# A change to a kernel

A Trainium2 kernel in raw Bass. Each change is traced through the code before it is run; then its result is given, and at the end why.

## The inputs

From the reference program:

~~~python
D_MODEL = 1024
BATCH = 1
SEQ = 256
DEPTH = 1
PLE_DIM = 256
HEAD_DIM = 64
D_MIX = D_MODEL
SB_HEADS = D_MIX // 2 // HEAD_DIM
RET_HEADS = D_MIX // 2 // HEAD_DIM
SB_WIDTH = SB_HEADS * HEAD_DIM
RET_WIDTH = RET_HEADS * HEAD_DIM
D_IN = 3 * SB_WIDTH + 4 * RET_WIDTH
Q_BLOCK = 128
RET_CHUNK = 128
ROPE_BASE = 10000.0
N_EXPERTS = 32
TOP_K = 4
D_EXPERT = D_MODEL
SWIGLU_LIMIT = 7.0
SWIGLU_ALPHA = 1.702
MOE_BLOCK = 128
EPS = 1e-6
DEPTH_2 = 2
CHUNK = 64
N_MIXERS = 2
N_LAYERS_A = (DEPTH_2 + 1) // 2
N_LAYERS_B = DEPTH_2 // 2
SGU_BLOCK = 128
SGU_WIDTH = 2 * D_MODEL
SGU_GROUPS = 16
SGU_GROUP_DIM = SGU_WIDTH // SGU_GROUPS
RWKV_HEAD_DIM = 64
RWKV_HEADS = D_MODEL // RWKV_HEAD_DIM
DECAY_LORA = 64
AAA_LORA = 64
MV_LORA = 32
GATE_LORA = 128
FFN_HIDDEN = 4 * D_MODEL
RMS_EPS = 1e-6
LN_EPS = 1e-5
GN_EPS = 64e-5
_drawn_inputs = setup_inputs
def setup_inputs(seed=0):
    out = dict(first_inputs(seed))
    for name, value in second_inputs(seed + 1).items():
        if name != "x":
            out[name + "_2"] = value
    return out
def setup_inputs(seed=0):
    import zlib
    import numpy as np
    out = dict(_drawn_inputs(seed))
    spreads = {}
    factors = {'sb_q_gain': 3.634,
     'sb_k_gain': 2.885,
     'b_up_gate': 5.627,
     'b_down': 6.476,
     'g_ple_norm': 8.0,
     'sgu_b_in_2': 6.988,
     'sgu_ln_g_2': 5.258,
     'sgu_ln_b_2': 8.0,
     'rwkv_w_lora_a_2': 8.0,
     'rwkv_w_lora_b_2': 8.0,
     'rwkv_a0_2': 7.311,
     'rwkv_k_k_2': 29.043,
     'rwkv_k_a_2': 5.419,
     'rwkv_ln_g_2': 6.317,
     'rwkv_ln_b_2': 28.106}
    for name, (base, spread) in spreads.items():
        noise = np.random.default_rng([zlib.crc32(name.encode()), seed]).standard_normal(out[name].shape)
        drawn = base * np.exp(spread * noise) if base else spread * noise
        out[name] = __import__('jax').numpy.asarray(drawn.astype(out[name].dtype))
    for name, factor in factors.items():
        out[name] = (out[name] * factor).astype(out[name].dtype)
    return out
~~~

## The kernel

This version passes the check below. Parts that the changes do not touch are left out, as marked.

~~~python
from contextlib import ExitStack
import numpy as np
import concourse.bass as bass
from concourse import mybir
F32 = mybir.dt.float32
F32R = mybir.dt.float32r
BF16 = mybir.dt.bfloat16
I32 = mybir.dt.int32
U32 = mybir.dt.uint32
ALU = mybir.AluOpType
ACT = mybir.ActivationFunctionType
AX = mybir.AxisListType
P = 128
T = 256
TC = T // P
D = 1024
KC = D // P
# ... lines 18 to 25 left out
CAP = 64
# ... lines 27 to 31 left out
RING = FRONT + 3
# ... lines 33 to 59 left out
        self.sem, self.n = sem, 0
# ... lines 61 to 64 left out
class Core:
    def __init__(self, nc, dram, out, ctx):
# ... lines 67 to 75 left out
        self.xT = ctx.enter_context(nc.sbuf_tensor("xT", [P, KC, T], F32))
# ... lines 77 to 79 left out
        self.stat = ctx.enter_context(nc.sbuf_tensor("stat", [P, 8], F32))
        self.banks = ctx.enter_context(nc.psum_tensor("banks", [P, 8, BANK], F32))
        self.dve_chain = Chain(ctx.enter_context(nc.semaphore("dve_chain")))
        self.act_chain = Chain(ctx.enter_context(nc.semaphore("act_chain")))
        self.root = ctx.enter_context(nc.sbuf_tensor("root", [P, 2, RH], F32))
    def dve_rstd(self, dve, ins, var, work=None):
        v, chain, n = self.nc.vector, self.dve_chain, var.shape[1]
# ... lines 87 to 96 left out
        def sb(name, shape, dt=F32):
            return es.enter_context(self.nc.sbuf_tensor(name, shape, dt))
        def sem(name):
            self.expert_semaphores.append(self.nc.alloc_semaphore(name))
            return self.expert_semaphores[-1]
# ... lines 102 to 106 left out
        self.number = sb("number", [P, BLOCKS * 2 * CAP])
# ... lines 108 to 117 left out
    def load_up(self, sp, e, q, slot=None, landed=None):
        sp.dma_start(slot or self.slot(UP_SLOT[q]), self.dram["w_up"][bass.ds(e * P, P), q * SLOT:(q + 1) * SLOT]).then_inc(
            landed or self.up_in[q], 16)
    def load_down(self, sp, e, h, slot=None, landed=None):
# ... lines 122 to 137 left out
    def semaphore(self, name):
# ... lines 139 to 145 left out
    def col(self, name, c=0, n=1):
        at = COLS[name][0] + c
        return self.cols[:, at:at + n]
# ... lines 149 to 153 left out
class Norm:
    def __init__(self, core, es, tag, gain, xn, first_bank=0):
        self.core, self.gain, self.xn, self.b0 = core, gain, xn, first_bank
        self.diagonal = core.semaphore(f"{tag}_diagonal")
        self.turned = core.semaphore(f"{tag}_turned")
        self.by_act = core.semaphore(f"{tag}_by_act")
        self.by_dve = core.semaphore(f"{tag}_by_dve")
    def dve_scales(self, dve, second_squared):
        c, v, chain = self.core, self.core.nc.vector, self.core.dve_chain
# ... lines 163 to 182 left out
    def act_take(self, act):
        c = self.core
        for b in (0, 2):
            act.wait_ge(self.turned, b + 1)
            for k in (2 * b, 2 * b + 1):
                c.nc.scalar.activation(c.xT[:, k, :], self._bank(b)[:, (k % 2) * T:(k % 2 + 1) * T], ACT.Copy,
                                       scale=c.col(self.gain, k)).then_inc(self.by_act, 1)
# ... lines 190 to 196 left out
    def act_high(self, act, high):
        c = self.core
        for k in range(KC):
            act.wait_ge(self.turned, k // 2 + 1)
            c.nc.scalar.activation(high[:, k, :], self._bank(k // 2)[:, (k % 2) * T:(k % 2 + 1) * T], ACT.Copy,
                                   scale=c.col(self.gain, k)).then_inc(self.by_act, 1)
# ... lines 203 to 214 left out
class Turn:
    def __init__(self, core, tag, gain, first_bank):
        self.core, self.gain, self.b0 = core, gain, first_bank
        self.turned = core.semaphore(f"{tag}_turned")
        self.high_done = core.semaphore(f"{tag}_high")
# ... lines 220 to 231 left out
    def act_high(self, act, high, k):
        c = self.core
        act.wait_ge(self.turned, k // 2 + 1)
        c.nc.scalar.activation(high[:, k, :], self._half_bank(k), ACT.Copy,
                               scale=c.col(self.gain, k)).then_inc(self.high_done, 1)
# ... lines 237 to 249 left out
def keep_busy(c, bank, n):
    for i in range(n):
        c.nc.tensor.matmul(c.banks[:, bank, 0:P], c.ident[:, :], c.ident[:, :], start=True, stop=True)
# ... lines 253 to 255 left out
        ins = nc.tensor.matmul(out, lhs[i], rhs[i], start=start and i == 0, stop=stop and i == n - 1)
    return ins
def mixer_stage(c):
# ... lines 259 to 271 left out
    with ExitStack() as es:
        def sb(name, shape, dt=F32):
            return es.enter_context(nc.sbuf_tensor(f"m_{name}", shape, dt))
        def sem(name):
            return c.semaphore(f"m_{name}")
# ... lines 277 to 280 left out
        squares = sb("squares", [P, TC, HW])
# ... lines 282 to 309 left out
        rstd, eps_sq = c.stat[:, 0:TC], c.stat[:, TC:2 * TC]
# ... lines 311 to 341 left out
        with nc.Block() as block:
# ... lines 343 to 385 left out
            def _(pe):
# ... lines 387 to 405 left out
                def scores(bank, keys, queries, p, stop):
                    for cols, rows in ((slice(0, T), slice(0, P)), (slice(T, DIAG), slice(P, T))):
                        for h in (2 * p, 2 * p + 1):
                            ins = nc.tensor.matmul(c.banks[:, bank + h % 2, cols], keys[half(h), p, rows],
                                                   queries[half(h), p, rows.start:T], start=cols.start == 0, stop=stop,
                                                   skip_group_check=True)
                    return ins
                def first(p):
# ... lines 414 to 416 left out
                def second(p):
# ... lines 418 to 421 left out
                    for h in (2 * p, 2 * p + 1):
                        out, s = c.banks[:, Z_B + h % 2, :], soft[:, h, :]
                        nc.tensor.matmul(out[:, P:T], allneg[:, :], s[:, T:DIAG], start=False, stop=False,
                                         skip_group_check=True)
                    for h in (2 * p, 2 * p + 1):
                        out, s = c.banks[:, Z_B + h % 2, :], soft[:, h, :]
                        ins = nc.tensor.matmul(out[:, 0:DIAG], sufsum[:, :], s[:, 0:DIAG], start=False, stop=True,
                                               skip_group_check=True)
                    ins.then_inc(arg_done, 1)
                def values(p):
# ... lines 432 to 439 left out
                    for h in heads:
                        nc.tensor.matmul(out[h][:, P:T], v[h][:, 1, :], w[h][:, T:DIAG], start=True, stop=False,
                                         skip_group_check=True)
                    for h in heads:
                        ins = nc.tensor.matmul(out[h][:, 0:T], v[h][:, 0, :], w[h][:, 0:T], start=False, stop=True,
                                               skip_group_check=True)
# ... lines 446 to 596 left out
            def _(act):
# ... lines 598 to 630 left out
                def take_y(p):
                    act.wait_ge(y_done, p + 1)
                    nc.scalar.activation(yT[:, p, :], c.banks[:, Y_B + p % 2, 0:T], ACT.Copy).then_inc(y_taken, 1)
                def take_values(at, which):
                    act.wait_ge(w_used, (at + 1) * KC)
                    act.wait_ge(rstd_ready, 1)
                    for tc in range(TC):
                        nc.scalar.activation(val[:, which, tc, :], c.banks[:, proj(at, tc), :], ACT.Copy,
                                             scale=rstd[:, tc:tc + 1]).then_inc(v_taken, 1)
# ... lines 640 to 644 left out
                for k in range(KC):
                    act.wait_ge(turned, k // 2 + 1)
                    nc.scalar.activation(x_part[0][:, k, :], c.banks[:, TURN_B + k // 2, (k % 2) * T:(k % 2 + 1) * T],
                                         ACT.Copy, scale=c.col("g_mix", k)).then_inc(x_high, 1)
# ... lines 649 to 698 left out
                for tc in range(TC):
                    nc.scalar.activation(gate[:, tc, :], c.banks[:, proj(6, tc), :], ACT.Silu,
                                         scale=rstd[:, tc:tc + 1]).then_inc(opened, 1)
                act.wait_ge(r_done, PAIRS)
                act.wait_ge(squares_read, 4)
                nc.scalar.activation(squares[:, :, :], c.banks[:, R_B:R_B + TC, :], ACT.Square).then_inc(r_squared, 1)
                for tc in range(TC):
                    act.wait_ge(yb_turned, tc + 1)
                    nc.scalar.activation(yT[:, PAIRS:2 * PAIRS, tc * P:(tc + 1) * P],
                                         c.banks[:, TURN_B + tc, :].rearrange("p (a t) -> p a t", a=PAIRS),
                                         ACT.Copy).then_inc(yb_taken, 1)
            @block.vector
            def _(dve):
# ... lines 712 to 732 left out
                def take_turned(first, g, done, scales):
                    a = g // 2
                    dve.wait_ge(done, g + 1)
                    vec.tensor_scalar(qkT[:, first + a, g % 2 * 2:g % 2 * 2 + 2, :].rearrange("p a b -> p (a b)"),
                                      c.banks[:, TURN_B + g, :], scales[a], None, ALU.mult).then_inc(took_dve, 1)
                def soften(p):
# ... lines 739 to 741 left out
                    vec.scalar_tensor_tensor(soft[:, s, :], positive[:, s, :], 2.0, z, ALU.mult, ALU.subtract).then_inc(
# ... lines 743 to 793 left out
                for k in range(KC):
                    dve.wait_ge(x_high, k // 2 * 2 + 2)
                    vec.scalar_tensor_tensor(x_part[1][:, k, :], c.banks[:, TURN_B + k // 2, (k % 2) * T:(k % 2 + 1) * T],
                                             c.col("g_mix", k), x_part[0][:, k, :], ALU.mult,
                                             ALU.subtract).then_inc(x_low, 1)
# ... lines 799 to 812 left out
                vec.tensor_copy(gain_col[:, 1:2], c.col("sb_k")).then_inc(rstd_ready, 1)
# ... lines 814 to 870 left out
def expert_stage(c):
# ... lines 872 to 874 left out
    with c.experts, ExitStack() as es:
        def sb(name, shape, dt=F32):
            return es.enter_context(nc.sbuf_tensor(name, shape, dt))
        def sem(name):
            return c.semaphore(name)
        c.stage_semaphores += c.expert_semaphores
        y, number, work_list = c.y, c.number, c.work_list
# ... lines 882 to 888 stand in the diff
        logits = sb("logits", [P, TC, E])
        top = sb("top", [P, TC, 8])
# ... lines 891 to 898 left out
        rank = sb("rank", [P, TC, E])
        spreadT = sb("spreadT", [2 * CAP, T])
# ... lines 901 to 903 left out
        bias = sb("bias", [3 * E, 2 * D])
        chooser = sb("chooser", [3 * E, E])
        bias_part = sb("bias_part", [3 * E, 2 * D], BF16)
# ... lines 907 to 917 stand in the diff
        def by_k(x, tc):
            return x[:, tc, :].rearrange("t (k p) -> t k p", k=KC)
        root_done, first_part, rest_done, second_part, third_part = (sem(n) for n in (
            "x_root_done", "first_part", "rest_done", "second_part", "third_part"))
        turned, by_act, squared = (sem(n) for n in ("x_turned", "x_by_act", "x_squared"))
        router_gained = sem("router_gained")
        routed, negated, exped, marked, ones_done, cleared = (sem(n) for n in (
            "routed", "negated", "exped", "marked", "ones_done", "cleared"))
# ... lines 926 to 929 left out
            "bias_in", "bias_split", "bias_rest", "chooser_in"))
        picked, spread_ready, spread_turned, spreadT_ready = (sem(n) for n in (
# ... lines 932 to 937 stand in the diff
            "down_used", "e_y_ready", "chosen_ready", "summed"))
        def listed_at(eng, at, top_value):
# ... lines 940 to 943 left out
        def times(i, m, a):
            if isinstance(i, tuple):
                n, one = i
                return n * (3 * m) + (one * m + a)
            return i * m + a
        with nc.Block() as block:
            @block.sync
            def _(sp):
                def load(e, n, at):
                    if n < UPS:
                        c.load_up(sp, e, n, slots[at], landed[at])
                    else:
                        c.load_down(sp, e, n - UPS, slots[at], landed[at])
                def item(n, one):
                    for s in range(FRONT):
                        if not isinstance(n, int) or one > 1 or s > 2:
                            ago, last = divmod(s - RING, FRONT)
                            if last < UPS:
                                sp.wait_ge(up_used, n * (3 * UPS) + ((one + ago) * UPS + last + 1))
# ... lines 963 to 969 stand in the diff
                        if s < UPS:
                            sp.wait_ge(up_used, i * UPS + (s + 1 - UPS))
                        else:
                            sp.wait_ge(down_used, i * DOWNS + (s - UPS + 1 - DOWNS))
                        load(e, s, (FRONT + s) % RING)
# ... lines 975 to 988 left out
            def _(pool):
                pool.wait_ge(c.router_in, 32)
                nc.gpsimd.tensor_tensor(c.w_router[:, :, :], c.w_router[:, :, :],
                                        c.col("g_ffn", 0, KC).unsqueeze(2).to_broadcast([P, KC, E]),
# ... lines 993 to 996 left out
                for lo in (E, CAP + E):
                    nc.gpsimd.memset(y[lo:lo + E, :], 0.0)
                    pool.drain()
                    nc.gpsimd.memset(spreadT[lo:lo + E, :], 0.0)
# ... lines 1001 to 1014 stand in the diff
                                                       start=a == 0 and tc == 0 and k == 0, stop=a == 2 and tc == TC - 1,
                                                       skip_group_check=True)
                    ins.then_inc(gathered, 1)
                def combine(stop):
                    for tc in range(TC):
                        for h in range(2):
                            half = slice(CAP * h, CAP * (h + 1))
                            ins = nc.tensor.matmul(c.banks[:, SUM + 2 * tc + h, :],
# ... lines 1023 to 1039 left out
                def open_sums():
# ... lines 1041 to 1043 left out
                    for i in range(2 * TC):
                        nc.tensor.matmul(c.banks[:, SUM + i, :], nothing[:, 0:P], nothing[:, :], start=True, stop=False)
                    pe.wait_ge(c.b_down_in, 32)
                def weights(i, n):
                    one = i[1] if isinstance(i, tuple) else 0 if isinstance(i, int) else 1
                    lap, at = divmod(FRONT * one + n, RING)
# ... lines 1050 to 1052 left out
                        pe.wait_ge(landed[at], 16)
                    else:
# ... lines 1055 to 1064 stand in the diff
                            turn_gates()
                        if k % 2 == 0:
                            up = weights(i, k // 2)
                        for bank, h, at in quarters:
                            o = (k % 2) * 2 * D + at
                            ins = nc.tensor.matmul(c.banks[CAP * h:CAP * (h + 1), bank, :], xsT[:, k, :],
# ... lines 1071 to 1073 left out
                    pe.wait_ge(chosen_ready, times(i, 1, 1))
                    pe.wait_ge(bias_split, 3)
                    for bank, h, at in quarters:
                        ins = nc.tensor.matmul(c.banks[CAP * h:CAP * (h + 1), bank, :], choose[:, :],
                                               bias_part[:, at:at + BANK], start=False, stop=True)
                    ins.then_inc(up_used, 1)
                    if first:
                        open_sums()
                    pe.wait_ge(y_ready, times(i, 1, 1))
                    pe.wait_ge(spreadT_ready, times(i, 1, 1))
                    combine(False)
                    pe.wait_ge(spread_ready, times(i, 1, 1))
                    for tc in range(TC):
                        ins = nc.tensor.transpose(c.banks[:, DOWN, tc * P:(tc + 1) * P], spread[:, tc, :],
# ... lines 1088 to 1094 stand in the diff
                        ins = nc.tensor.transpose(c.banks[:, TURN, j * P:(j + 1) * P],
                                                  act_h[:, j:BANK:KC // 2], c.ident[:, :])
                    ins.then_inc(h_turned, 1)
                    pe.wait_ge(hT_ready, times(i, 1, 2))
                    pe.wait_ge(spreadT_ready, times(i, 1, 2))
                    for k in range(KC):
                        j, half = k % (KC // 2), k // (KC // 2)
                        at = j * P + half * CAP
                        if j == 0:
                            down = weights(i, UPS + half)
# ... lines 1105 to 1118 left out
                for k in range(KC):
                    pe.wait_ge(by_act, k // 2 + 1)
                    for tc in range(TC):
                        ins = nc.tensor.matmul(c.banks[:, LOGIT, tc * E:(tc + 1) * E], c.xT[:, k, tc * P:(tc + 1) * P],
                                               c.w_router[:, k, :], start=k == 0 and tc == 0, stop=k == KC - 1,
                                               skip_group_check=True)
# ... lines 1125 to 1130 stand in the diff
                    if tc:
                        nc.tensor.matmul(out, ones[:, :], chosen[:, 0, 0, :], start=True, stop=False)
                    ins = nc.tensor.matmul(out, c.upto[:, :], chosen[:, tc, 0, :], start=not tc, stop=True)
                ins.then_inc(ranked, 1)
                for tc in range(TC):
# ... lines 1136 to 1142 stand in the diff
                item(0, True)
                with pe.Fori(0, (E - 2) // 3) as n:
# ... lines 1145 to 1156 left out
            def _(act):
                def item(i):
                    act.wait_ge(glu_ready, i + 1)
                    nc.scalar.activation(sig[:, :], glu[:, :], ACT.Sigmoid, scale=ALPHA).then_inc(sig_ready, 1)
                    act.wait_ge(spread_turned, i + 1)
                    nc.scalar.activation(spreadT[:, :], c.banks[:, DOWN, 0:T], ACT.Copy).then_inc(spreadT_ready, 1)
                    act.wait_ge(h_turned, i + 1)
# ... lines 1164 to 1184 stand in the diff
                                         accum_out=gate_sum[:, tc:tc + 1]).then_inc(exped, 1)
                act.wait_ge(bias_in, 48)
                for i in range(3):
                    if i:
# ... lines 1189 to 1194 stand in the diff
                with act.Fori(1, items) as i:
                    item(i)
# ... lines 1197 to 1210 stand in the diff
                    v.tensor_tensor(bias[at, :], bias[at, :], bias_part[at, :], ALU.subtract).then_inc(bias_rest, 1)
                def summed_hits(pair):
                    chain(dve, v.tensor_tensor(pair[:, :, 0:2, :], pair[:, :, 0:2, :], pair[:, :, 2:4, :], ALU.add))
                def pick_item(e, b):
                    for tc in range(TC):
# ... lines 1216 to 1221 stand in the diff
                                    ALU.mult).then_inc(xs_ready, 1)
                def choose_item(e):
                    v.tensor_copy(choose[:, :], chooser[:, bass.ds(e, 1)].to_broadcast([3 * E, CAP])).then_inc(
                        chosen_ready, 1)
                def item(i, e, b, after, first):
                    if not first:
                        dve.wait_ge(spread_turned, i)
                    for tc in range(TC):
                        ins = v.tensor_scalar(spread[:, tc, :], number[:, bass.ds(b * (2 * CAP), 2 * CAP)],
                                              rank[:, tc, bass.ds(e, 1)], gates[:, tc, bass.ds(e, 1)],
                                              ALU.is_equal, ALU.mult)
                    ins.then_inc(spread_ready, 1)
                    dve.wait_ge(gathered, i + 1)
                    pick_item(*after)
                    dve.wait_ge(up_used, i * UPS + UPS)
                    v.tensor_scalar(glu[:, :], c.banks[:, GLU, :], LIMIT, None, ALU.min).then_inc(glu_ready, 1)
                    v.tensor_scalar(lin[:, :], c.banks[:, LIN, :], LIMIT, -LIMIT, ALU.min, ALU.max).then_inc(
# ... lines 1239 to 1244 left out
                    v.tensor_tensor(act_h[:, :], lin[:, :], sig[:, :], ALU.mult).then_inc(h_ready, 1)
                    choose_item(after[0])
# ... lines 1247 to 1253 stand in the diff
                v.nop().then_inc(root_done, 1)
                dve.wait_ge(c.router_in, 32)
                dve.wait_ge(c.r_const_in, 64)
                dve.wait_ge(routed, 1)
                for tc in range(TC):
                    ins = v.scalar_tensor_tensor(logits[:, tc, :], c.banks[:, LOGIT, tc * E:(tc + 1) * E],
                                                 rstd[:, tc:tc + 1], c.b_router[:, :], ALU.mult, ALU.add)
# ... lines 1261 to 1268 left out
                chain(dve, v.tensor_tensor(hit[:, 0, :, :, :], c.expert_no[:, :].unsqueeze(1).unsqueeze(1).to_broadcast(
                    [P, TC, TOPK, E]), top_f[:, :, 0:TOPK].unsqueeze(3).to_broadcast([P, TC, TOPK, E]), ALU.is_equal))
                v.tensor_tensor(hit[:, 1, :, 0:2, :], hit[:, 0, :, 0:2, :], hit[:, 0, :, 2:4, :], ALU.add)
                chain(dve, v.tensor_scalar(neg_max[:, :], top[:, :, 0], -1.0, None, ALU.mult))
                chain(dve, v.tensor_tensor(chosen[:, :, :, :], hit[:, 1, :, 0:1, :].to_broadcast([P, TC, BLOCKS - 1, E]),
# ... lines 1274 to 1300 stand in the diff
                                           gate_sum[:, :].unsqueeze(2).to_broadcast([P, TC, TOPK]), ALU.mult))
                chain(dve, v.tensor_tensor(hit[:, 1, :, :, :], hit[:, 0, :, :, :],
                                           gate[:, :, :].unsqueeze(3).to_broadcast([P, TC, TOPK, E]), ALU.mult))
                summed_hits(hit[:, 1, :, :, :])
                v.tensor_tensor(gates[:, :, :], hit[:, 1, :, 0, :], hit[:, 1, :, 1, :], ALU.add).then_inc(gates_ready, 1)
                rest_of_bias(1)
# ... lines 1307 to 1315 left out
                dve.wait_ge(gates_turned, 1)
                for lo in (0, CAP):
# ... lines 1318 to 1323 stand in the diff
                    item(i, listed_at(dve, i + EXPERT_AT, E - 1), listed_at(dve, i + BLOCK_AT, BLOCKS - 1),
                         (listed_at(dve, i + (EXPERT_AT + 1), E - 1), listed_at(dve, i + (BLOCK_AT + 1), BLOCKS - 1)),
                         False)
                for tc in range(TC):
                    for h in range(2):
                        dve.wait_ge(summed, 2 * tc + h + 1)
                        s = c.x[:, tc, h * BANK:(h + 1) * BANK]
                        v.tensor_tensor(s, s, c.banks[:, SUM + 2 * tc + h, :], ALU.add)
def embedding_stage(c):
# ... lines 1333 to 1337 left out
    with ExitStack() as es:
        def sb(name, shape, dt=F32):
            return es.enter_context(nc.sbuf_tensor(f"p_{name}", shape, dt))
        def sem(name):
            return c.semaphore(f"p_{name}")
# ... lines 1343 to 1351 left out
        rstd, rstd_ready = c.stat[:, 0:TC], sem("rstd_ready")
# ... lines 1353 to 1355 left out
        def low(eng, vec, k):
            eng.wait_ge(w_high, k + 1)
            vec.tensor_tensor(w_part[1][:, k, :], w_raw[:, k, :], w_part[0][:, k, :], ALU.subtract).then_inc(
                w_low[k % 2], 1)
        with nc.Block() as block:
# ... lines 1361 to 1389 left out
            def _(act):
                def high(k):
                    act.wait_ge(gate_in[k // 2], 16)
                    nc.scalar.activation(w_part[0][:, k, :], w_raw[:, k, :], ACT.Copy).then_inc(w_high, 1)
# ... lines 1394 to 1400 left out
                for i in range(2 * TC):
# ... lines 1402 to 1404 left out
                    nc.scalar.activation(opened[:, i % 2, :], c.banks[:, 4 + i, :], ACT.Sigmoid,
                                         scale=rstd[:, i // 2:i // 2 + 1]).then_inc(sig_done, 1)
# ... lines 1407 to 1423 left out
def gating_stage(c):
# ... lines 1425 to 1431 left out
    with ExitStack() as es:
        def sem(name):
            return c.semaphore(name)
        def sb(name, shape, dt=F32):
            return es.enter_context(nc.sbuf_tensor(name, shape, dt))
# ... lines 1437 to 1461 left out
        rstd = c.stat[:, 0:TC]
# ... lines 1463 to 1480 left out
        with nc.Block() as block:
# ... lines 1482 to 1576 left out
            def _(act):
# ... lines 1578 to 1612 left out
                for tc in range(TC):
                    act.wait_ge(v_centred, 1)
                    act.wait_ge(v_square, tc)
                    nc.scalar.activation(centred, v_t[:, tc, :], ACT.Square, bias=mom[:, 0, tc:tc + 1],
                                         accum_out=mom[:, 1, tc:tc + 1]).then_inc(v_square, 1)
# ... lines 1618 to 1662 left out
            def _(dve):
                chain, v = c.dve_chain, nc.vector
                def low(j, first=0, last=KC):
                    for k in range(first, last, 2):
                        dve.wait_ge(w_high, KC * j + k + 1)
                        v.tensor_tensor(w_part[1][:, k, :], raw[j % 2][:, k * BANK:(k + 1) * BANK],
                                        w_part[0][:, k, :], ALU.subtract).then_inc(w_low[0], 1)
# ... lines 1670 to 1683 left out
                for tc in range(TC):
                    v.tensor_scalar(c.diag[:, tc, :], c.ident[:, :], rstd[:, tc:tc + 1], None, ALU.mult).then_inc(
# ... lines 1686 to 1723 left out
                def low_out(f):
                    dve.wait_ge(w_high, OUT0 + f + 1)
                    v.tensor_tensor(out_place(1, f), out_raw(f), out_place(0, f), ALU.subtract).then_inc(
                        w_low[0], 1)
                def gated(b):
                    dve.wait_ge(s_done, b + 1)
                    bank = c.banks[:, b, :].rearrange("p (g c i) -> p g c i", g=2, c=TC)
# ... lines 1731 to 1735 left out
                def low_y(b):
                    dve.wait_ge(y_high, b + 1)
                    at = slice(2 * b, 2 * b + 2)
                    v.tensor_tensor(y_part[1][:, at, :], uT[:, at, :], y_part[0][:, at, :], ALU.subtract).then_inc(
# ... lines 1740 to 1764 left out
class EmbeddingWeights:
    def __init__(self, core):
        nc, d = core.nc, core.dram
        self.semaphores = []
        def sem(name):
            self.semaphores.append(nc.alloc_semaphore(f"p_{name}"))
            return self.semaphores[-1]
        with ExitStack() as es:
            es.enter_context(nc.sbuf_tensor("p_below_weights", [P, SLOT], F32))
# ... lines 1774 to 1789 left out
class GatingWeights:
    def __init__(self, core):
        nc = core.nc
        self.semaphores = []
        def sem(name):
            self.semaphores.append(nc.alloc_semaphore(f"g_{name}"))
            return self.semaphores[-1]
        with ExitStack() as es:
            es.enter_context(nc.sbuf_tensor("g_below_ring", [P, 4 * 4096], F32))
# ... lines 1799 to 1809 left out
class FeedForwardWeights:
    def __init__(self, core, layer, offset):
        nc, d = core.nc, core.dram
        self.semaphores = []
        def sem(name):
            self.semaphores.append(nc.alloc_semaphore(f"f{layer}_{name}"))
            return self.semaphores[-1]
        with ExitStack() as es:
            if offset:
                es.enter_context(nc.sbuf_tensor(f"f{layer}_below_ring", [P, offset], F32))
# ... lines 1820 to 1836 left out
def ffn_stage(c, layer):
# ... lines 1838 to 1842 left out
    with ExitStack() as es:
        def sb(name, shape, dt=F32):
            return es.enter_context(nc.sbuf_tensor(f"f{layer}_{name}", shape, dt))
        def sem(name):
            return c.semaphore(f"f{layer}_{name}")
# ... lines 1848 to 1880 left out
        with nc.Block() as block:
# ... lines 1882 to 1890 left out
            def _(pe):
# ... lines 1892 to 1896 left out
                def body(i, s, last):
# ... lines 1898 to 1908 left out
                    def down(j):
                        pe.wait_ge(h_low, chunks + (j + 1 + FC))
                        pe.wait_ge(w2_low, chunks + (j + 1))
                        for tc in range(TC):
                            for o in range(2):
                                for n, (h, w) in enumerate(((h_hi, w2_hi), (h_hi, w2_lo), (h_lo, w2_hi))):
                                    ins = nc.tensor.matmul(
                                        c.banks[:, OUT + 2 * tc + o, :], h[:, j, tc * P:(tc + 1) * P],
                                        w[:, j, o * BANK:(o + 1) * BANK], start=False,
                                        stop=last and j == FC - 1 and n == 2)
                                if last and j == FC - 1:
                                    ins.then_inc(out_done, 1)
                        if not (last and j == FC - 1):
# ... lines 1922 to 1931 stand in the diff
            @block.scalar
            def _(act):
                def high1(s, count, j):
# ... lines 1935 to 1938 left out
                    nc.scalar.activation(w1_hi[:, j, :, :], w1_raw[s][:, :, j * P:(j + 1) * P],
                                         ACT.Copy).then_inc(w1_high, 1)
                def high2(s, count, j):
                    act.wait_ge(w2_in[s], count)
                    nc.scalar.activation(w2_hi[:, j, :], w2_raw[s][:, j, :], ACT.Copy).then_inc(w2_high, 1)
# ... lines 1944 to 1952 left out
                def body(i, s, last):
                    chunks = i * (2 * FC) + s * FC
                    nxt, count1, count2 = 1 - s, i * 16 + 16, i * 16 + (16 + 16 * s)
                    def work(j):
# ... lines 1957 to 1961 left out
                        nc.scalar.activation(h_hi[:, j, :], relu[:, j, :], ACT.Square).then_inc(h_high, 1)
# ... lines 1963 to 1972 left out
            def _(dve):
                vec = nc.vector
                def low1(s, count, j):
                    dve.wait_ge(w1_high, count)
                    vec.tensor_tensor(w1_lo[:, j, :, :], w1_raw[s][:, :, j * P:(j + 1) * P], w1_hi[:, j, :, :],
                                      ALU.subtract).then_inc(w1_low, 1)
                def low2(s, count, j):
                    dve.wait_ge(w2_high, count)
                    vec.tensor_tensor(w2_lo[:, j, :], w2_raw[s][:, j, :], w2_hi[:, j, :],
                                      ALU.subtract).then_inc(w2_low, 1)
# ... lines 1983 to 1991 left out
                def body(i, s, last):
# ... lines 1993 to 1997 left out
                    def work(j):
# ... lines 1999 to 2002 left out
                        vec.tensor_tensor(h_lo[:, j, :], square[:, j, :], h_hi[:, j, :], ALU.subtract).then_inc(
# ... lines 2004 to 2021 left out
def rwkv_stage(c):
# ... lines 2023 to 2032 left out
    with ExitStack() as es:
        def sb(name, shape, dt=F32):
            return es.enter_context(nc.sbuf_tensor(f"w_{name}", shape, dt))
        def sem(name):
            return c.semaphore(f"w_{name}")
# ... lines 2038 to 2164 left out
        with nc.Block() as block:
# ... lines 2166 to 2260 left out
            def _(pe):
# ... lines 2262 to 2481 left out
                def y_from_state(*chunks):
                    for h in range(RH):
                        for n in chunks:
                            tc, j = divmod(n, J)
                            ins = nc.tensor.matmul(
# ... lines 2487 to 2489 left out
                                skip_group_check=True)
# ... lines 2491 to 2885 left out
        core = Core(nc, dram, out, ctx)
# ... lines 2887 to 2909 left out
        "number": np.tile(np.tile(np.arange(1, T + 1).reshape(BLOCKS, 1, CAP), (1, 2, 1)).reshape(1, -1), (P, 1)).astype(f32),
# ... lines 2911 to 2918 left out
    def col(v):
        return v.reshape(-1, P).T
# ... lines 2921 to 2929 left out
    rows = {"ret_q": a["ret_q_gain"], "ret_k": a["ret_k_gain"],
            "gn_g": a["ret_gn_gain"], "gn_b": a["ret_gn_bias"], "b_router": a["b_router"], "inv_freq": inv_freq,
            "b_v": a["sgu_b_in_2"][0, SGU:], "ln_g": a["sgu_ln_g_2"], "ln_b": a["sgu_ln_b_2"],
            "b_s": a["sgu_b_s_2"], "final": a["final_norm_g_2"], "rln_g": a["rwkv_ln_g_2"],
            "rln_b": a["rwkv_ln_b_2"]}
# ... lines 2935 to 2962 left out
~~~

## The check

Each version is built for the chip and then run in the instruction-level simulator with its race detector on. The run must end, and the outputs must be finite and agree with the reference within bounds. A version can fail by a data race, a semaphore race, a deadlock, NaN or inf, wrong values, a read of memory that it has not written, or a refusal by the build. The simulator fills memory that was never written with NaN and refuses most reads of bytes that still belong to an earlier tile.

## Change 1, to the kernel above

~~~diff
--- before.py
+++ after.py
@@ -882,7 +882,8 @@
         more = sb("more_slots", [P, (RING - FRONT) * SLOT])
         slots = [c.slot(i) for i in UP_SLOT + DOWN_SLOT] + [more[:, i * SLOT:(i + 1) * SLOT] for i in range(RING - FRONT)]
         landed = c.up_in + c.down_in + [sem(f"slot_in{i}") for i in range(FRONT, RING)]
-        rest = slots[RING - 1][:, 0:TC * D].rearrange("p (c n) -> p c n", c=TC)
+        squares = slots[RING - 1][:, 0:TC * D].rearrange("p (c n) -> p c n", c=TC)
+        rest = c.xT[:, :, :].rearrange("p k t -> p (k t)").rearrange("p (c n) -> p c n", c=TC)
         parts = sb("parts", [P, 3, TC, D], BF16)
         ones = sb("ones", [P, P])
         nothing = sb("nothing", [1, BANK], BF16)
@@ -907,11 +908,12 @@
         choose = sb("choose", [3 * E, CAP], BF16)
         xsT = sb("xsT", [P, KC, CAP])
         pick = sb("pick", [P, TC, CAP], BF16)
+        first_pick = sb("first_pick", [P, TC, CAP])
         spread = sb("spread", [P, TC, 2 * CAP])
         glu, sig, lin, act_h = (c.xT[:, 2 * i:2 * i + 2, :].rearrange("p k t -> p (k t)") for i in range(4))
         hT = sb("hT", [P, BANK])
         rstd = c.stat[:, 0:TC]
-        GLU, LIN, DOWN, TURN, SUM = 0, 1, 2, 3, 4
+        GLU, LIN, DOWN, TURN, SUM, IDLE = 0, 1, 2, 3, 4, 5
         TURN_X, LOGIT, RANK, EXTRA, GATES = 4, 0, 1, 6, 7
         def rows(x, tc):
             return x[:, tc, :].rearrange("t (p k) -> t k p", k=KC)
@@ -932,6 +934,7 @@
             "picked", "spread_ready", "spread_turned", "spreadT_ready"))
         gathered, xs_ready, up_used, halves_read = (sem(n) for n in (
             "gathered", "xs_ready", "up_used", "halves_read"))
+        half_gathered, half_ready = sem("half_gathered"), sem("half_ready")
         glu_ready, sig_ready, h_ready, h_turned, hT_ready = (sem(n) for n in (
             "glu_ready", "sig_ready", "h_ready", "h_turned", "hT_ready"))
         down_used, y_ready, chosen_ready, summed = (sem(n) for n in (
@@ -963,7 +966,7 @@
                             else:
                                 sp.wait_ge(down_used, n * (3 * DOWNS) + ((one + ago) * DOWNS + last + 1 - UPS))
                         elif s == 2:
-                            sp.wait_ge(third_part, TC)
+                            sp.wait_ge(root_done, 1)
                         load(n * 3 + one, s, (FRONT * one + s) % RING)
                 def late_item(i, e):
                     for s in range(FRONT):
@@ -1001,14 +1004,31 @@
                     pool.drain()
                 nc.gpsimd.memset(nothing[:, :], 0.0).then_inc(cleared, 1)
                 pool.drain()
+                for tc in range(TC):
+                    pool.wait_ge(first_part, tc + 1)
+                    nc.gpsimd.tensor_tensor(rest[:, tc, :], rest[:, tc, :], parts[:, 0, tc, :],
+                                            ALU.subtract).then_inc(rest_done, 1)
+                for tc in range(TC):
+                    pool.wait_ge(second_part, tc + 1)
+                    nc.gpsimd.tensor_tensor(parts[:, 2, tc, :], rest[:, tc, :], parts[:, 1, tc, :],
+                                            ALU.subtract).then_inc(third_part, 1)
             @block.tensor
             def _(pe):
+                def first_gather():
+                    pe.wait_ge(picked, 1)
+                    for bank, ks, done in ((TURN, range(KC // 2), half_gathered), (DOWN, range(KC // 2, KC), gathered)):
+                        for k in ks:
+                            for tc in range(TC):
+                                ins = nc.tensor.matmul(c.banks[:, bank, k * CAP:(k + 1) * CAP], rows(c.x, tc)[:, k, :],
+                                                       first_pick[:, tc, :], start=tc == 0 and k == ks[0],
+                                                       stop=tc == TC - 1, skip_group_check=True)
+                        ins.then_inc(done, 1)
                 def gather(n, first=False):
                     pe.wait_ge(picked, n + 1)
+                    if first:
+                        pe.wait_ge(third_part, TC)
                     for a in range(3):
                         for tc in range(TC):
-                            if first:
-                                pe.wait_ge((first_part, second_part, third_part)[a], tc + 1)
                             for k in range(KC):
                                 ins = nc.tensor.matmul(c.banks[:, TURN, k * CAP:(k + 1) * CAP],
                                                        parts[:, a, tc, k * P:(k + 1) * P], pick[:, tc, :],
@@ -1055,10 +1075,15 @@
                         pe.wait_ge(landed[at], i * 16 + 16 * (lap + 1 + 2 * ((E - 2) // 3) - (E - 1)))
                     return slots[at]
                 def item(i, first):
-                    pe.wait_ge(xs_ready, times(i, 1, 1))
+                    if first:
+                        pe.wait_ge(half_ready, 1)
+                    else:
+                        pe.wait_ge(xs_ready, times(i, 1, 1))
                     pe.wait_ge(halves_read, times(i, 1, 1))
                     quarters = [(bank, h, bank * D + h * BANK) for bank in (GLU, LIN) for h in range(2)]
                     for k in range(KC):
+                        if first and k == KC // 2:
+                            pe.wait_ge(xs_ready, 1)
                         if first and k == 3:
                             finish_list()
                         if first and k == 5:
@@ -1088,7 +1113,7 @@
                                                   c.ident[:, :])
                     ins.then_inc(spread_turned, 1)
                     pe.wait_ge(hT_ready, times(i, 1, 1))
-                    gather(times(i, 1, 1))
+                    gather(times(i, 1, 1), first)
                     pe.wait_ge(h_ready, times(i, 1, 1))
                     pe.wait_ge(xs_ready, times(i, 1, 2))
                     for j in range(KC // 2):
@@ -1125,6 +1150,7 @@
                 ins.then_inc(routed, 1)
                 pe.wait_ge(c.r_const_in, 64)
                 pe.wait_ge(ones_done, 1)
+                keep_busy(c, IDLE, 12)
                 pe.wait_ge(marked, 1)
                 for tc in range(TC):
                     out = c.banks[:, RANK, tc * E:(tc + 1) * E]
@@ -1136,7 +1162,7 @@
                     ins = nc.tensor.matmul(c.banks[0:E3, EXTRA, 0:1], chosen[:, tc, :, :].rearrange("p b e -> p (b e)"),
                                            ones[:, 0:1], start=tc == 0, stop=tc == 1)
                 ins.then_inc(ranked, 1)
-                gather(0, True)
+                first_gather()
                 pe.wait_ge(flagged, 1)
                 nc.tensor.matmul(c.banks[0:E3, EXTRA, 1:2], c.upto[0:E3, 0:E3], flag[:, :], start=True,
                                  stop=True).then_inc(placed, 1)
@@ -1164,21 +1190,21 @@
                     nc.scalar.activation(hT[:, :], c.banks[:, TURN, :], ACT.Copy).then_inc(hT_ready, 1)
                     act.wait_ge(down_used, i * DOWNS + DOWNS)
                     nc.scalar.activation(y[:, :], c.banks[:, DOWN, :], ACT.Copy).then_inc(y_ready, 1)
+                def first_of(tc):
+                    c.act_chain(act, nc.scalar.activation(by_k(rest, tc), rows(c.x, tc), ACT.Copy,
+                                                          scale=rstd[:, tc:tc + 1]))
+                    nc.scalar.activation(parts[:, 0, tc, :], rest[:, tc, :], ACT.Copy).then_inc(first_part, 1)
                 for s in (spreadT_ready, hT_ready, y_ready):
                     act.nop().then_inc(s, 1)
-                nc.scalar.activation(rest[:, 1, :], c.x[:, 1, :], ACT.Square, accum_out=c.stat[:, 1:2]).then_inc(
+                nc.scalar.activation(squares[:, 1, :], c.x[:, 1, :], ACT.Square, accum_out=c.stat[:, 1:2]).then_inc(
                     squared, 1)
                 for b in range(KC // 2):
                     act.wait_ge(turned, b + 1)
                     nc.scalar.activation(c.xT[:, 2 * b:2 * b + 2, :].rearrange("p k t -> p (k t)"),
                                          c.banks[:, TURN_X + b, :], ACT.Copy).then_inc(by_act, 1)
                 act.wait_ge(root_done, 1)
-                for tc in range(TC):
-                    nc.scalar.activation(by_k(parts[:, 0, :, :], tc), rows(c.x, tc), ACT.Copy,
-                                         scale=rstd[:, tc:tc + 1]).then_inc(first_part, 1)
-                for tc in range(TC):
-                    act.wait_ge(rest_done, tc + 1)
-                    nc.scalar.activation(parts[:, 1, tc, :], rest[:, tc, :], ACT.Copy).then_inc(second_part, 1)
+                act.wait_ge(routed, 1)
+                first_of(0)
                 act.wait_ge(negated, 1)
                 for tc in range(TC):
                     nc.scalar.activation(gate[:, tc, :], top[:, tc, 0:TOPK], ACT.Exp, bias=neg_max[:, tc:tc + 1],
@@ -1189,6 +1215,11 @@
                         act.wait_ge(bias_rest, i)
                     at = slice(0, (3 - i) * E)
                     nc.scalar.activation(bias_part[at, :], bias[at, :], ACT.Copy).then_inc(bias_split, 1)
+                    if i == 0:
+                        first_of(1)
+                    if i < TC:
+                        act.wait_ge(rest_done, i + 1)
+                        nc.scalar.activation(parts[:, 1, i, :], rest[:, i, :], ACT.Copy).then_inc(second_part, 1)
                 act.wait_ge(gates_taken, 1)
                 item(0)
                 items = count(act)
@@ -1197,14 +1228,6 @@
             @block.vector
             def _(dve):
                 chain, v = c.dve_chain, nc.vector
-                def rest_of(tc):
-                    dve.wait_ge(first_part, tc + 1)
-                    v.scalar_tensor_tensor(by_k(rest, tc), rows(c.x, tc), rstd[:, tc:tc + 1],
-                                           by_k(parts[:, 0, :, :], tc), ALU.mult, ALU.subtract).then_inc(rest_done, 1)
-                def last_part(tc):
-                    dve.wait_ge(second_part, tc + 1)
-                    v.tensor_tensor(parts[:, 2, tc, :], rest[:, tc, :], parts[:, 1, tc, :], ALU.subtract).then_inc(
-                        third_part, 1)
                 def rest_of_bias(i):
                     dve.wait_ge(bias_split, i + 1)
                     at = slice(0, (2 - i) * E)
@@ -1216,6 +1239,16 @@
                         ins = v.tensor_scalar(pick[:, tc, :], number[:, bass.ds(b * (2 * CAP), CAP)],
                                               rank[:, tc, bass.ds(e, 1)], None, ALU.is_equal)
                     ins.then_inc(picked, 1)
+                def pick_first():
+                    for tc in range(TC):
+                        ins = v.tensor_scalar(first_pick[:, tc, :], number[:, 0:CAP], rank[:, tc, 0:1],
+                                              rstd[:, tc:tc + 1], ALU.is_equal, ALU.mult)
+                    ins.then_inc(picked, 1)
+                def take_first(bank, ks, came, ready):
+                    dve.wait_ge(came, 1)
+                    v.tensor_tensor(xsT[:, ks, :], c.banks[:, bank, :].rearrange("p (k s) -> p k s", k=KC)[:, ks, :],
+                                    c.col("g_ffn_rows", 0, KC)[:, ks].unsqueeze(2).to_broadcast([P, KC // 2, CAP]),
+                                    ALU.mult).then_inc(ready, 1)
                 def take_gathered():
                     v.tensor_tensor(xsT[:, :, :], c.banks[:, TURN, :].rearrange("p (k s) -> p k s", k=KC),
                                     c.col("g_ffn_rows", 0, KC).unsqueeze(2).to_broadcast([P, KC, CAP]),
@@ -1247,7 +1280,7 @@
                     dve.wait_ge(gathered, i + 2)
                     take_gathered()
                 v.nop().then_inc(halves_read, 1)
-                chain(dve, v.tensor_tensor_reduce(rest[:, 0, :], c.x[:, 0, :], c.x[:, 0, :], 1.0, 0.0, ALU.mult,
+                chain(dve, v.tensor_tensor_reduce(squares[:, 0, :], c.x[:, 0, :], c.x[:, 0, :], 1.0, 0.0, ALU.mult,
                                                   ALU.add, c.stat[:, 0:1]))
                 dve.wait_ge(squared, 1)
                 c.dve_rstd(dve, v.tensor_scalar(rstd, rstd, 1.0 / D, EPS, ALU.mult, ALU.add), rstd)
@@ -1274,27 +1307,23 @@
                                            hit[:, 1, :, 1:2, :].to_broadcast([P, TC, BLOCKS - 1, E]), ALU.add))
                 v.nop().then_inc(marked, 1)
                 v.nop().then_inc(negated, 1)
-                rest_of(0)
-                rest_of(1)
                 dve.wait_ge(ranked, 1)
                 chain(dve, v.tensor_tensor(rank[:, :, :], c.banks[:, RANK, 0:TC * E].rearrange("p (c e) -> p c e", c=TC),
                                            chosen[:, :, 0, :], ALU.mult))
-                pick_item(0, 0)
+                pick_first()
                 dve.wait_ge(ranked, 2)
                 v.tensor_tensor(flag[:, :], c.banks[0:E3, EXTRA, 0:1], c.extra_col[0:E3, 0:1], ALU.is_gt).then_inc(
                     flagged, 1)
                 dve.wait_ge(chooser_in, 16)
-                last_part(0)
-                last_part(1)
                 choose_item(0)
-                dve.wait_ge(gathered, 1)
-                take_gathered()
-                rest_of_bias(0)
+                take_first(TURN, slice(0, KC // 2), half_gathered, half_ready)
+                take_first(DOWN, slice(KC // 2, KC), gathered, xs_ready)
                 dve.wait_ge(placed, 1)
                 dve.wait_ge(flagged, 1)
                 chain(dve, v.tensor_tensor(place[:, :], c.banks[0:E3, EXTRA, 1:2], flag[:, :], ALU.mult))
                 v.tensor_scalar(spot[:, :], number[0:E3, 0:MAX_EXTRA], place[:, :], None, ALU.is_equal).then_inc(
                     spotted, 1)
+                rest_of_bias(0)
                 dve.wait_ge(exped, TC)
                 chain(dve, v.reciprocal(gate_sum[:, :], gate_sum[:, :]))
                 chain(dve, v.tensor_tensor(gate[:, :, :], gate[:, :, :],
@@ -1318,6 +1347,7 @@
                     ins = v.tensor_copy(spreadT[lo:lo + E, :], c.banks[lo:lo + E, GATES, 0:T])
                 ins.then_inc(gates_taken, 1)
                 dve.wait_ge(gates_ready, 1)
+                dve.wait_ge(third_part, TC)
                 item(0, 0, 0, (1, 0), True)
                 items = count(dve)
                 with dve.Fori(1, items) as i:
@@ -1922,10 +1952,10 @@
                             ins.then_inc(down_done, 1)
                     up(0)
                     up(1)
+                    down(0)
                     up(2)
-                    down(0)
+                    down(1)
                     up(3)
-                    down(1)
                     down(2)
                     down(3)
                 blocks(pe, body)
~~~

### Trace

1. Inventory, in diff order.
   - `squares` takes the view of `slots[RING - 1]`. `rest` moves onto `c.xT`.
   - `first_pick` is new, F32, [P, 2, 64], 512 bytes per partition. `IDLE = 5` is a new bank name.
   - New semaphores are `half_gathered` and `half_ready`.
   - The sync wait at `s == 2` becomes `root_done` 1.
   - GpSimd gains four subtractions on `rest` and `parts`.
   - PE gains `first_gather` (banks 3 and 2), a `third_part` wait in `gather`, a split wait in `item`, and `keep_busy(c, IDLE, 12)`.
   - ScalarE gains `first_of`, with `second_part` interleaved among the bias splits.
   - VectorE loses `rest_of` and `last_part`, gains `pick_first` and `take_first`, moves `rest_of_bias(0)`, and waits `third_part` before `item(0)`.
   - The FFN issues `down(0)` and `down(1)` one place earlier.

2. Is slot RING-1 free when its DMA starts? For `one=1, s=2` the index is (6+2)%9 = 8 if FRONT is 6, in any case RING-1. VectorE's `squares[:, 0, :]` write is in `chain(...)`. ScalarE's `squares[:, 1, :]` write increments `squared`, and VectorE waits for it before `root_done`. No later line uses `squares`, because `rest` has left the slot. The DMA is ordered.

3. Does `rest` on `c.xT` hit live data? `rest[:,0]` covers xT k=0..3 and `rest[:,1]` covers k=4..7. ScalarE writes xT in four `by_act` copies, and PE reads all of it for the logits and then increments `routed`. ScalarE has `act.wait_ge(routed, 1)` before `first_of(0)`, which covers both the reads and the earlier writes. `first_of(1)` comes later on the same queue.

4. The other end of that alias: `glu`, `sig`, `lin` and `act_h` are the same bytes. VectorE writes glu and lin in `item(0)`, after `dve.wait_ge(third_part, TC)`. `third_part` 2 means both final GpSimd reads are done, and these follow `second_part` 2, so ScalarE's reads are done too. ScalarE's `sig` write waits `glu_ready`. Later items never touch `rest`.

5. The chain of parts. `first_of(tc)` writes `by_k(rest, tc)` from `rows(c.x, tc)` times rstd, with `act_chain` between that write and the copy that reads it. Then `parts[:,0,tc]` is bf16(rest), in (k p) order, the layout `gather` reads at `k*P`. GpSimd waits `first_part` tc+1 and subtracts in place. ScalarE waits `rest_done` i+1 and writes `parts[:,1]`. GpSimd waits `second_part` tc+1 and writes `parts[:,2]`. The Trainium skill's GPSIMD page warns that consecutive Pool instructions are no barrier. Here GpSimd's reread of `rest` passes through `rest_done` to ScalarE and `second_part` back, so it is fenced. All operands are SBUF, legal for GpSimd.

6. `first_gather` values. `pick_first` gives (number == rank) * rstd. Both pointer scalars are F32, rank was chained, and unchosen tokens have rank 0 while numbers start at 1. Block 0 is `number[:, 0:CAP]`, as `pick_item(0, 0)` had. The matmul gives sum over t of x[t, p*8+k]·pick[t, s], the same row order as the parts. Both operands are F32.

7. PSUM flags in it. Bank TURN: k=0, tc=0 starts and clears the bank's bits. k=0, tc=1 adds; k=1, tc=0 finds clear bits and overwrites; k=3 ends at column 255. Bank DOWN: k=4 starts at column 256, k=7 ends at 511. Each column range gets both tc contributions. `take_first` reads exactly k 0..3 of TURN and 4..7 of DOWN, with gain `[:, ks]` of shape [P,4] broadcast to [P,4,64]. Shapes agree.

8. Bank conflicts. While VectorE reads bank 3, PE may be writing bank 2: different banks. The next PE write of bank 2 is the spread transpose, behind `spread_ready` 1, later on VectorE than both takes. The next write of bank 3 is `gather(1)`, behind `picked` 2. PE's item writes banks 0 and 1 after `half_ready`, and VectorE's chained rank read and logit read precede that. Bank 5 for `keep_busy`: ScalarE's last read of TURN_X+1 was seen through `by_act` 4 in the logit loop. Closed.

9. Does PE read the second half of xsT too early? k=0..3 need `half_ready`, and k==4 waits `xs_ready` 1. VectorE's second write is on other bytes.

10. Counts. `picked`: `pick_first` 1, `pick_item` in item(0) 2, and `gather(1)` waits 2. `gathered`: 1 from `first_gather`, 2 from `gather(1)`; VectorE waits 1, then 2. `xs_ready`: 1 from the second `take_first`, 2 from `take_gathered`, matching `times(0,1,2)`. In the first loop trip i=1: `picked` waits 3, `gathered` waits 2 then 3; no offset moved. In the last trip `first` is false too.

11. A cycle at start-up? PE order: ranked, `picked`, gathers, `flagged`, `placed`, item k=0. VectorE order: rank, pick, flagged, choose, two takes, placed, spotted, `rest_of_bias(0)`. ScalarE reaches `bias_split` 1 after `first_of(0)`, the exps and `bias_in`, none waiting on PE past `routed`. It then waits `rest_done` 1, needing only `first_part` 1. At i=1 it needs `bias_rest` 1, which VectorE gives after `bias_split` 1. At i=2 it needs `bias_rest` 2, from `rest_of_bias(1)` after the gates, and `exped` is already done. VectorE's `third_part` wait needs `second_part` 2, issued at i=1. PE's `finish_list` at k==3 stands on unprinted waits; `spotted` needs no later PE work. No cycle in printed lines.

12. The FFN reorder. `down(0)` waits `h_low` and `w2_low` for chunk 0, now before `up(2)` is issued. Can either need `up(2)`? Printed work goes relu j, square j, h_hi, h_lo, by j. The lines ordering ScalarE and VectorE bodies are left out, so a conversion waiting on `up(2)` before work(0) finishes cannot be excluded. In natural order work(0) depends on `up(0)`. `down(1)` likewise needs only `up(1)`. Accumulation uses start=False and the stop stays on the last j, so values are unchanged.

13. Space grows by 512 bytes and semaphores by two; the full totals cannot be formed from printed lines. `first_pick` is allocated after the ring slots, so the slots do not move.

14. Weighing. The riskiest new access is `rest` inside `c.xT`; `act.wait_ge(routed, 1)` closes its start and `dve.wait_ge(third_part, TC)` its end. What remains are the unseen FFN order and the space total. The forecast is a pass.

Verdict before the run: it passes the check (chance of passing: 83 in 100).

### Result

The version passed the check. It also gave the right result on a Trainium2 chip.

## Why change 1 passed

A near version failed with a data race:

~~~text
RaceCondition: Single-core race (core 0)
WRITE(xT) without proper synchronization with prior op READ(xT) which is Pool instruction #73, but this WRITE is only synchronized with Pool instructions through #72.
Prior Instruction I-1800 :  PL TensorTensor wait:S[second_part_2]>=1 out=[dt.bfloat16@parts_set+4096:[[6144, 128], [1, 1024]]] in=[dt.float32@xT_set:[[2048, 128], [1, 1024]], dt.bfloat16@parts_set+2048:[[6144, 128], [1, 1024]]] op=AluOpType.subtract  update:S[third_part_2]++1
[cut]
~~~

From that version to this one:

~~~diff
--- before.py
+++ after.py
@@ -1348,4 +1348,5 @@
                 ins.then_inc(gates_taken, 1)
                 dve.wait_ge(gates_ready, 1)
+                dve.wait_ge(third_part, TC)
                 item(0, 0, 0, (1, 0), True)
                 items = count(dve)
~~~

The riskiest place is the new home of `rest`, which now shares `c.xT` with `glu`, `sig`, `lin` and `act_h`. ScalarE's `act.wait_ge(routed, 1)` guards the start, because PE has then finished reading xT for the logits.

The end needs its own guard. GpSimd's last subtraction for each tc reads `rest` and increments `third_part`. VectorE writes `glu` and `lin` into the same bytes in `item(0)`. The waits on `gathered` and `up_used` do not cover those reads, since `first_gather` uses `c.x` and `first_pick`, and PE waits for `third_part` only in the later `gather`.

The near version lacks `dve.wait_ge(third_part, TC)` before `item(0, 0, 0, (1, 0), True)`. Its message names the prior read: the GpSimd subtraction that waits `second_part_2` >= 1, reads xT from its start and writes `parts`, instruction #73. The xT write was ordered only through #72, likely the second `rest` subtraction, which ScalarE sees through `rest_done`. The message does not print the writer; it is likely VectorE's `glu` write.

The rule comes from the message: a write must be ordered after the earlier read of the same bytes. With `TC` = 2 the wait covers both last reads, and `second_part` before them covers ScalarE's reads.

The trace in hindsight. The forecast was right. Step 4 decided it: it found the shared bytes and closed them with `dve.wait_ge(third_part, TC)`, the one line the near version lacks. Step 3 closed the other end with `routed`.

Step 12 rested on left-out lines of the FFN bodies, step 11 on the unprinted waits of `finish_list`, and step 13 on a space total that cannot be formed. The simulator pass settles these for the check: no deadlock, and the build fits. The correct result on the chip is separate evidence that the version ran there. No chip run of the near version is shown.

To carry over. When a scratch buffer is moved onto memory that later stages reuse and its last reader moves to another engine, check that the first later writer waits for that engine's final read, not merely for a semaphore that covers its earlier instructions.
